# A change to a kernel

A Trainium2 kernel in raw Bass. Each change is traced through the code before it is run; then its result is given, and at the end why.

## The inputs

From the reference program:

~~~python
D_MODEL = 1024
BATCH = 1
SEQ = 2048
DEPTH = 1
HEAD_DIM = 64
ATTN_WIDTH = D_MODEL // 2
N_HEADS = ATTN_WIDTH // HEAD_DIM
N_KV_HEADS = 2
KV_GROUP = N_HEADS // N_KV_HEADS
KV_WIDTH = N_KV_HEADS * HEAD_DIM
WINDOW = 128
ATTN_BLOCK = 128
ROPE_THETA = 10000.0
NEG_INF = -1e30
LRU_WIDTH = D_MODEL - ATTN_WIDTH
LRU_BLOCKS = 8
LRU_BLOCK_DIM = LRU_WIDTH // LRU_BLOCKS
CONV_WIDTH = 4
LRU_C = 8.0
MIX_WIDTH = ATTN_WIDTH + LRU_WIDTH
IN_WIDTH = ATTN_WIDTH + 2 * KV_WIDTH + 2 * LRU_WIDTH
N_EXPERTS = 64
TOP_K = 8
N_GROUPS = 8
TOPK_GROUPS = 4
D_EXPERT = D_MODEL // 4
ROUTED_SCALE = 2.5
MOE_BLOCK = 128
ALPHA = (2.0 * DEPTH) ** 0.25
BETA = (8.0 * DEPTH) ** -0.25
NORM_EPS = 1e-5
kernel_name = "hymba_swa_rglru_moe_deepnorm"
_drawn_inputs = setup_inputs
def setup_inputs(seed: int = 0) -> dict:
    key = jax.random.key(seed)
    ks = jax.random.split(key, 32)
    L = DEPTH
    f32 = jnp.float32
    def nrm(k, shape, scale):
        return jax.random.normal(k, shape, f32) * scale
    u = jax.random.uniform(ks[8], (L, LRU_WIDTH), f32, minval=0.9, maxval=0.999)
    s = u ** (1.0 / LRU_C)
    lam = jnp.log(s) - jnp.log1p(-s)
    return {
        "x": nrm(ks[0], (BATCH, SEQ, D_MODEL), 1.0),
        "w_in": nrm(ks[1], (L, D_MODEL, IN_WIDTH), D_MODEL ** -0.5),
        "conv_w": nrm(ks[2], (L, CONV_WIDTH, LRU_WIDTH), CONV_WIDTH ** -0.5),
        "conv_b": nrm(ks[3], (L, LRU_WIDTH), 0.02),
        "w_rg": nrm(ks[4], (L, LRU_BLOCKS, LRU_BLOCK_DIM, LRU_BLOCK_DIM), LRU_BLOCK_DIM ** -0.5),
        "b_rg": nrm(ks[5], (L, LRU_WIDTH), 0.02),
        "w_ig": nrm(ks[6], (L, LRU_BLOCKS, LRU_BLOCK_DIM, LRU_BLOCK_DIM), LRU_BLOCK_DIM ** -0.5),
        "b_ig": nrm(ks[7], (L, LRU_WIDTH), 0.02),
        "lam": lam,
        "sinks": nrm(ks[9], (L, N_HEADS), 0.5),
        "g_attn": 1.0 + nrm(ks[10], (L, ATTN_WIDTH), 0.02),
        "g_lru": 1.0 + nrm(ks[11], (L, LRU_WIDTH), 0.02),
        "w_out": nrm(ks[12], (L, MIX_WIDTH, D_MODEL), MIX_WIDTH ** -0.5 * BETA),
        "ln1_g": 1.0 + nrm(ks[13], (L, D_MODEL), 0.02),
        "ln1_b": nrm(ks[14], (L, D_MODEL), 0.02),
        "w_router": nrm(ks[15], (L, D_MODEL, N_EXPERTS), D_MODEL ** -0.5),
        "e_bias": nrm(ks[16], (L, N_EXPERTS), 0.01),
        "w_gate": nrm(ks[17], (L, N_EXPERTS, D_MODEL, D_EXPERT), D_MODEL ** -0.5),
        "w_up": nrm(ks[18], (L, N_EXPERTS, D_MODEL, D_EXPERT), D_MODEL ** -0.5),
        "w_down": nrm(ks[19], (L, N_EXPERTS, D_EXPERT, D_MODEL), D_EXPERT ** -0.5 * BETA),
        "ws_gate": nrm(ks[20], (L, D_MODEL, D_EXPERT), D_MODEL ** -0.5),
        "ws_up": nrm(ks[21], (L, D_MODEL, D_EXPERT), D_MODEL ** -0.5),
        "ws_down": nrm(ks[22], (L, D_EXPERT, D_MODEL), D_EXPERT ** -0.5 * BETA),
        "ln2_g": 1.0 + nrm(ks[23], (L, D_MODEL), 0.02),
        "ln2_b": nrm(ks[24], (L, D_MODEL), 0.02),
    }
def setup_inputs(seed=0):
    import zlib
    import numpy as np
    out = dict(_drawn_inputs(seed))
    spreads = {}
    factors = {'b_rg': 4.924, 'b_ig': 4.215, 'sinks': 4.88, 'ln2_g': 2.912, 'ln2_b': 2.849}
    for name, (base, spread) in spreads.items():
        noise = np.random.default_rng([zlib.crc32(name.encode()), seed]).standard_normal(out[name].shape)
        drawn = base * np.exp(spread * noise) if base else spread * noise
        out[name] = __import__('jax').numpy.asarray(drawn.astype(out[name].dtype))
    for name, factor in factors.items():
        out[name] = (out[name] * factor).astype(out[name].dtype)
    return out
~~~

## The kernel

This version passes the check below. Parts that the changes do not touch are left out, as marked.

~~~python
from contextlib import ExitStack
import numpy as np
import concourse.bass as bass
from concourse import mybir
P = 128
D = 1024
SEQ = 2048
TILES = SEQ // P
KC = D // P
HD = 64
HEADS = 8
KVH = 2
# ... lines 13 to 21 left out
EXPERTS = 64
TOP_K = 8
EGROUPS = 8
EG_SIZE = EXPERTS // EGROUPS
TOPK_GROUPS = 4
FE = 256
ROUTED_SCALE = 2.5
BLOCKS = SEQ * TOP_K // P + EXPERTS
ROW_W = D + EXPERTS
ROWS = SEQ + P
ALPHA = 2.0 ** 0.25
EPS = 1e-5
NEG = -1e30
# ... lines 35 to 46 left out
AX = mybir.AxisListType
class Marks:
    def __init__(self, sem, per_turn, lead=0):
        self.sem, self.per_turn, self.lead = sem, per_turn, lead
    def wait(self, eng, turn, count):
        eng.wait_ge(self.sem, turn * self.per_turn + (count + self.lead))
def carry_wait(eng, passed):
    eng.sem_inc(passed, 1)
class Bank:
    def __init__(self, ctx, nc, name, shape, uses, sem, lead=0):
        self.tile = ctx.enter_context(nc.psum_tensor(name, shape, F))
        self.full = Marks(sem(name + "_full").sem, uses, lead)
        self.done = Marks(sem(name + "_done").sem, uses, lead)
# ... lines 60 to 67 left out
def bcast(ap, axis, n):
    pairs = [list(x) for x in ap.ap]
    pairs.insert(axis, [0, n])
    return bass.AP(tensor=ap.tensor, offset=ap.offset, ap=pairs)
def mixer(nc, passed, x, w_in, conv_w, conv_b, w_rg, b_rg, w_ig, b_ig, lam, sinks, g_attn, g_lru,
          ident_h, cos_h, sin_h, mask_h, maskf_h, mixed, ssa, ssl):
    spent = []
    with ExitStack() as ctx:
        def sb(name, shape, dt=F):
            return ctx.enter_context(nc.sbuf_tensor(name, shape, dt))
        def sem(name, per_turn=1):
            spent.append(nc.alloc_semaphore(name=name))
            return Marks(spent[-1], per_turn)
# ... lines 81 to 89 left out
        wr = sb("wr", [P, LC, P])
        wi = sb("wi", [P, LC, P])
        ident = sb("ident", [P, P])
# ... lines 93 to 95 left out
        low = sb("low", [P, P], I32)
# ... lines 97 to 100 left out
        sp = sb("sp", [P, 8, LC])
        nsink = sb("nsink", [P, HEADS])
        first = sb("first", [P, GROUPS])
# ... lines 104 to 111 left out
        V = sb("V", [P, GROUP + 1, P])
        S = sb("S", [P, HEADS, P])
# ... lines 114 to 117 left out
        mx, nm, ds, es, den, dtot, rden = (small[:, i, :] for i in range(7))
# ... lines 119 to 130 left out
        last = GROUP - 1
# ... lines 132 to 135 left out
        psT = [Bank(ctx, nc, f"psT{i}", [P, 8, P], 8, sem, GROUP // 2) for i in range(2)]
# ... lines 137 to 141 left out
        consts_in = sem("consts_in", 0)
# ... lines 143 to 165 left out
        ring = sem("ring", 2)
# ... lines 167 to 204 left out
            def load_x(t, g):
                b, u = T[f"x{t}"]
                b.wait_full(sp_, g, u)
                carry_wait(sp_, passed)
                with sp_.If(g < GROUPS - 1):
                    row = nc.s_assert_within(((g + 2) & (GROUPS - 1)) * GT + t * P, 0, SEQ - P,
                                             skip_runtime_bounds_check_because="the group's number is masked")
                    sp_.dma_start(xs[t][:], x[0, bass.ds(row, P), :]).then_inc(x_in[t].sem, 16)
                with sp_.Else():
                    sp_.nop()
# ... lines 215 to 666 left out
class Step:
    def __init__(self, turn, k):
        self.n, self.turn, self.slot = turn * 2 + k, turn + k // 2, k % 2
    def next(self):
        return Step(self.turn, 1) if self.slot == 0 else Step(self.turn, 2)
    def wait(self, eng, sem, behind=0, per=1, of=None):
        eng.wait_ge(sem, (self.n + 1 - behind) * per + ((of - per) if of else 0))
    def wait_two_behind(self, eng, sem):
        if not (isinstance(self.n, int) and self.n == 0):
            eng.wait_ge(sem, self.n - 1)
    def wait_slot(self, eng, sems, behind=0, per=1):
        eng.wait_ge(sems[self.slot], (self.turn + 1 - behind) * per)
def nothing(s):
    pass
def two_deep(eng, steps, head, tail):
# ... lines 682 to 689 left out
    for f in heads:
        f(Step(0, 0))
    with eng.Fori(0, steps // 2 - 1) as i:
        for k in range(2):
            both(Step(i, k + 1), Step(i, k))
    last = steps // 2 - 1
    both(Step(last, 1), Step(last, 0))
    for f in tails:
        f(Step(last, 1))
def loads_ahead(eng, steps, load, store, last_store=None):
    load(Step(0, 0))
    with eng.Fori(0, steps // 2 - 2) as i:
        for k in range(2):
            load(Step(i, k + 1))
            store(Step(i, k))
    turn = steps // 2 - 2
    load(Step(turn, 1))
# ... lines 707 to 713 stand in the diff
        def ps(name, shape):
            return ctx.enter_context(nc.psum_tensor(name, shape, F))
        def sem(name):
            return ctx.enter_context(nc.semaphore(name))
        wo = raw_gu[:].rearrange("p s k n -> p (s k n)").rearrange("p (k n) -> p k n", n=D)
        wo_hi = sb("wo_hi", [P, KC, D], FR)
        wo_lo = sb("wo_lo", [P, KC, D], FR)
        wr = sb("wrouter", [P, KC, EXPERTS])
        ident = sb("ident2", [P, P])
# ... lines 723 to 729 stand in the diff
        mT = [sb(f"mT{i}", [P, KC, P]) for i in range(2)]
# ... lines 731 to 767 stand in the diff
        mlo_s = sem("mlo_s")
# ... lines 769 to 823 stand in the diff
            nc.gpsimd.memset(nhalf[:], -0.5).then_inc(consts_set, 1)
# ... lines 825 to 841 stand in the diff
                act.dma_start(wr[:], w_router[0].rearrange("(k p) n -> p k n", p=P)).then_inc(consts_in, 16)
                act.dma_start(ident[:], ident_h).then_inc(consts_in, 16)
# ... lines 844 to 1009 stand in the diff
        def ps(name, shape):
            return ctx.enter_context(nc.psum_tensor(name, shape, F))
        def sem(name):
            return ctx.enter_context(nc.semaphore(name))
        BF = mybir.dt.bfloat16
        s_gu = sb("s_gu", [P, 2, KC, 2 * FE], FR)
        s_d = sb("s_d", [P, 2, FE // P, D], FR)
# ... lines 1017 to 1021 left out
        ident = sb("ident3", [P, P])
# ... lines 1023 to 1044 left out
        hT = [sb(f"hT4_{i}", [P, KC, P]) for i in range(2)]
# ... lines 1046 to 1054 left out
        OB = [sb(f"OB{i}", [P, TOP_K, BLOCKS], FR) for i in range(2)]
# ... lines 1056 to 1064 left out
        consts_in = sem("consts3_in")
# ... lines 1066 to 1098 left out
        def _(sp):
# ... lines 1100 to 1104 left out
            def load_h(n):
# ... lines 1106 to 1108 left out
                sp.dma_start(h[n % 2][:], htab[n * P:(n + 1) * P, 0:D]).then_inc(h_in[n % 2], 16)
            def store(n):
                sp.wait_ge(out_s, n + 1)
                sp.dma_start(acc[n * P:(n + 1) * P, :], out[n % 2][:]).then_inc(acc_out[n % 2], 16)
            load_hT(0)
            sp.dma_start(trif[:], tri_h[:, 0, :]).then_inc(consts_in, 16)
            sp.dma_start(token[:], token_h).then_inc(consts_in, 16)
            sp.dma_start(ident[:], ident_h).then_inc(consts_in, 16)
# ... lines 1117 to 1119 left out
            sp.dma_start(htab[SEQ:ROWS, :].rearrange("p (a b) -> p a b", b=EXPERTS),
                         bcast(zeros, 1, ROW_W // EXPERTS)).then_inc(pads_out, 16)
            sp.dma_start(acc[SEQ:ROWS, :].rearrange("p (a b) -> p a b", b=EXPERTS),
                         bcast(zeros, 1, D // EXPERTS)).then_inc(pads_out, 16)
            prefetch_first(sp)
            load_hT(2)
            load_hT(3)
            sp.wait_ge(shared_hi_s, PIECES)
            sp.wait_ge(shared_lo_s, PIECES)
            prefetch_second(sp)
            for n in range(TILES):
                store(n)
                if n + 2 < TILES:
                    load_h(n + 2)
                if n + 4 < TILES:
# ... lines 1135 to 1140 stand in the diff
            for n, (raw, hi, lo) in enumerate(gu_pieces + d_pieces):
                pool.wait_ge(shared_hi_s, n + 1)
                nc.gpsimd.tensor_tensor(lo, raw, hi, ALU.subtract).then_inc(shared_lo_s, 1)
            pool.wait_ge(shared_lo_s, PIECES)
        @block.scalar
        def _(act):
            act.dma_start(iota[:], bcast(iota_h, 0, P)).then_inc(late_in, 16)
            act.dma_start(blockno[:], blockno_h).then_inc(late_in, 16)
            act.dma_start(pad[:], pad_h).then_inc(late_in, 16)
            nc.scalar.activation(cumb[:], cum[:], ACT.Copy).then_inc(cast_s, 1)
            def high(n):
                act.wait_ge(hT_in[n % 2], 16 * (n // 2 + 1))
                if n >= 2:
                    act.wait_ge(gu_s, n - 1)
                nc.scalar.activation(hT_hi[n % 2][:], hT[n % 2][:], ACT.Copy).then_inc(hThi_s, 1)
# ... lines 1156 to 1160 left out
            def high_HT(n):
# ... lines 1162 to 1164 left out
                nc.scalar.activation(HT_hi[:], psH[:, 0:FE].rearrange("p (a b) -> p a b", a=2), ACT.Copy).then_inc(HThi_s, 1)
# ... lines 1166 to 1180 left out
        def _(dve):
            done = [0]
            def link(ins):
                done[0] += 1
                ins.then_inc(seq, 1)
                dve.wait_ge(seq, done[0])
            def low(n):
                dve.wait_ge(hThi_s, n + 1)
                nc.vector.tensor_tensor(hT_lo[n % 2][:], hT[n % 2][:], hT_hi[n % 2][:], ALU.subtract).then_inc(hTlo_s, 1)
# ... lines 1190 to 1377 left out
        def sb(name, shape, dt=F):
            return ctx.enter_context(nc.sbuf_tensor(name, shape, dt))
        def ps(name, shape):
            return ctx.enter_context(nc.psum_tensor(name, shape, F))
        def sem(name):
            return ctx.enter_context(nc.semaphore(name))
        HALF = KC // 2
# ... lines 1385 to 1388 left out
        ident = sb("ident5", [P, P])
# ... lines 1390 to 1398 left out
        gi = [sb(f"gi{i}", [P, 1], I32) for i in range(2)]
# ... lines 1400 to 1409 left out
        turned = [sem(f"turned{i}") for i in range(2)]
# ... lines 1411 to 1439 left out
            def next(self):
                return within((self.word >> NEXT_BIT) & (EXPERTS - 1), 0, EXPERTS - 1)
# ... lines 1442 to 1531 left out
            def high(src, dst, done):
                carry_wait(act, passed)
                nc.scalar.activation(dst, src, ACT.Copy).then_inc(done, 1)
# ... lines 1535 to 1587 left out
            def low(n, src, hi, dst):
                nc.vector.tensor_tensor(dst, src, hi, ALU.subtract).then_inc(dlo_s if n == 2 else gulo_s, 1)
# ... lines 1590 to 1731 left out
def final_norm(nc, passed, ln2_g, ln2_b, acc, out):
    PAIRS = TILES // 2
    with ExitStack() as ctx:
        def sb(name, shape, dt=F):
            return ctx.enter_context(nc.sbuf_tensor(name, shape, dt))
        def sem(name):
            return ctx.enter_context(nc.semaphore(name))
        gain = sb("gain6", [P, D])
        bias = sb("bias6", [P, D])
        nhalf = sb("nhalf6", [P, 1])
# ... lines 1742 to 1744 left out
        st = sb("st6", [P, 2, 6])
        mv = sb("mv6", [P, PAIRS, 2])
# ... lines 1747 to 1750 left out
        ve = sb("ve6", [P, TILES])
        rstd = sb("rstd6", [P, TILES])
        nmr = sb("nmr6", [P, TILES])
# ... lines 1754 to 1760 left out
        stat_s = sem("stat6_s")
# ... lines 1762 to 1767 left out
        zn_s = sem("zn6_s")
        zg_s = sem("zg6_s")
# ... lines 1770 to 1786 left out
            def link(ins):
                done[0] += 1
                ins.then_inc(small_s, 1)
                pool.wait_ge(small_s, done[0])
            def factors(t, mean, ready):
                link(nc.gpsimd.tensor_tensor(rstd[:, t:t + 1], ve[:, t:t + 1], nhalf[:], ALU.pow))
                nc.gpsimd.tensor_tensor(nmr[:, t:t + 1], mean, rstd[:, t:t + 1], ALU.mult).then_inc(ready, 1)
# ... lines 1794 to 1819 left out
        def _(act):
# ... lines 1821 to 1833 left out
            def normalise(t):
                act.wait_ge((even_s, odd_s)[t % 2], t // 2 + 1)
                nc.scalar.activation(o[:, t, :], z[:, t, :], ACT.Identity, scale=rstd[:, t:t + 1],
                                     bias=nmr[:, t:t + 1]).then_inc(zn_s, 1)
# ... lines 1838 to 1875 left out
def decoder_layer(nc, x, w_in, conv_w, conv_b, w_rg, b_rg, w_ig, b_ig, lam, sinks, g_attn, g_lru, w_out,
                  ln1_g, ln1_b, w_router, e_bias, w_gate, w_up, w_down, ws_gate, ws_up, ws_down, ln2_g, ln2_b,
                  ident_h, cos_h, sin_h, mask_h, maskf_h, before_h, tri_h, token_h, blockno_h, iota_h, pad_h, out):
    mixed = nc.dram_tensor("mixed", [TILES, P, KC, P], F).ap()
    htab = nc.dram_tensor("htab", [ROWS, ROW_W], F).ap()
    hT_d = nc.dram_tensor("hT_d", [TILES, P, KC, P], F).ap()
    acc = nc.dram_tensor("acc", [ROWS, D], F).ap()
    with ExitStack() as ctx:
        def sb(name, shape, dt=F):
            return ctx.enter_context(nc.sbuf_tensor(name, shape, dt))
        ssa = sb("ssa", [P, TILES])
        ssl = sb("ssl", [P, TILES])
        idx = sb("idx", [P, WORDS], I32)
        table = sb("table", [1, WORDS + W_SLOTS + EXPERTS], I32)
        n_turns = sb("n_turns", [1, 1], I32)
        passed = ctx.enter_context(nc.semaphore("passed"))
        spent = mixer(nc, passed, x, w_in, conv_w, conv_b, w_rg, b_rg, w_ig, b_ig, lam, sinks, g_attn, g_lru,
              ident_h, cos_h, sin_h, mask_h, maskf_h, mixed, ssa, ssl)
        raw_gu = sb("raw_gu", [P, W_SLOTS, KC, 2 * FE])
        raw_d = sb("raw_d", [P, W_SLOTS, FE // P, D])
        loaded = [ctx.enter_context(nc.semaphore(n)) for n in ("gate_in", "up_in", "down_in")]
# ... lines 1897 to 1902 stand in the diff
            load_expert(eng, w_gate, w_up, w_down, 0, 0, raw_gu, raw_d, loaded)
        def prefetch_second(eng):
            for sm in loaded:
                eng.wait_ge(sm, 16)
            load_expert(eng, w_gate, w_up, w_down, 1, 1, raw_gu, raw_d, loaded)
        with ExitStack() as routing:
            def sbr(name, shape):
                return routing.enter_context(nc.sbuf_tensor(name, shape, F))
            mask = sbr("mask", [P, TILES, EXPERTS])
            cum = sbr("cum", [P, TILES + 1, EXPERTS])
            dpf = sbr("dpf", [P, TILES, TOP_K])
# ... lines 1914 to 1922 stand in the diff
    f = np.float32
    inv = (10000.0 ** (-np.arange(0, HD, 2) / HD)).astype(f)
    ang = np.arange(SEQ, dtype=f)[:, None] * inv[None, :]
    i = np.arange(P)
    low = i[None, :] <= i[:, None]
    g = np.arange(EGROUPS)
    return {
# ... lines 1930 to 1932 left out
        "mask_h": low.astype(np.int32),
        "maskf_h": np.stack([low.T, ~low.T], 1).astype(f),
# ... lines 1935 to 1941 left out
_INS = ["x", "w_in", "conv_w", "conv_b", "w_rg", "b_rg", "w_ig", "b_ig", "lam", "sinks", "g_attn", "g_lru", "w_out",
        "ln1_g", "ln1_b", "w_router", "e_bias", "w_gate", "w_up", "w_down", "ws_gate", "ws_up", "ws_down",
        "ln2_g", "ln2_b"]
_OUTS = [((1, SEQ, D), "float32")]
def kernel(**inputs):
# ... lines 1947 to 1953 left out
    for name in _INS + list(consts):
        a = _np.ascontiguousarray(inputs[name] if name in inputs else consts[name])
        arrays[f"in_{name}_dram"] = a
        args.append(nc.dram_tensor(f"in_{name}_dram", a.shape, _mybir.dt.from_np(a.dtype), kind="ExternalInput").ap())
    for i, (shape, dtype) in enumerate(_OUTS):
        dt = _mybir.dt.from_np(_np.dtype(dtype))
        args.append(nc.dram_tensor(f"out_{i}_dram", shape, dt, kind="ExternalOutput").ap())
# ... lines 1961 to 1964 left out
~~~

## The check

Each version is built for the chip and then run in the instruction-level simulator with its race detector on. The run must end, and the outputs must be finite and agree with the reference within bounds. A version can fail by a data race, a semaphore race, a deadlock, NaN or inf, wrong values, a read of memory that it has not written, or a refusal by the build. The simulator fills memory that was never written with NaN and refuses most reads of bytes that still belong to an earlier tile. The race detector takes semaphore waits and drains, with what follows from them, as order. Queue order serves between TensorE's matmuls and transposes, except in the row-tile case below; on another engine it does not order a compute instruction's write after an earlier compute instruction's read, whatever the distance. It also counts as data races, when nothing orders them, two engines on one PSUM bank and 32-partition quadrant, reads included; two matmuls from different row tiles of one tiling mode into one bank and quadrant; and two Pool instructions in which different Q7 cores both read or both write the same 16 partitions, the cores being counted from each operand's start partition. A wait on an engine's compute instruction covers its earlier compute instructions. Most reads of SBUF or PSUM bytes last written under another tensor's name are refused, padding included.

## Change 1, to the kernel above

~~~diff
--- before.py
+++ after.py
@@ -707,7 +707,9 @@
     for n in range(4):
         (store if n < 2 or last_store is None else last_store)(Step(turn, n))
 def output_and_route(nc, passed, x, w_out, ln1_g, ln1_b, w_router, e_bias, ident_h, before_h, mixed, ssa, ssl,
-                     htab, hT_d, mask, cum, raw_gu, prefetch, row_out, hT_out, spent):
+                     htab, hT_d, mask, cum, raw_gu, prefetch, row_out, hT_out, wt_out, spent):
+    HALF = KC // 2
+    routes = [(t, 2) for t in range(0, TILES - 2, 2)] + [(TILES - 2, 1), (TILES - 1, 1)]
     with ExitStack() as ctx:
         def sb(name, shape, dt=F):
             return ctx.enter_context(nc.sbuf_tensor(name, shape, dt))
@@ -723,7 +725,7 @@
         before = sb("before", [P, EGROUPS, EGROUPS])
         gain = sb("gain1", [P, D])
         bias = sb("bias1", [P, D])
-        ebias = sb("ebias", [P, EXPERTS])
+        ebias = sb("ebias", [P, 2, EXPERTS])
         rms = sb("rms", [P, 2, TILES])
         eps = sb("eps2", [P, 1])
         nhalf = sb("nhalf2", [P, 1])
@@ -731,37 +733,34 @@
         xt = [sb(f"xt{i}", [P, D]) for i in range(2)]
         mT_hi = [sb(f"mT_hi{i}", [P, KC, P], FR) for i in range(2)]
         mT_lo = [sb(f"mT_lo{i}", [P, KC, P], FR) for i in range(2)]
-        xa = sb("xa", [P, D])
         z = sb("z", [P, D])
-        zn = sb("zn", [P, D])
-        row = [sb(f"row{i}", [P, ROW_W]) for i in range(2)]
+        h = [sb(f"h2_{i}", [P, D]) for i in range(2)]
         hT = [sb(f"hT{i}", [P, KC, P]) for i in range(2)]
         st = sb("st", [P, 2, 6])
         mv = sb("mv", [P, 2])
         ve = sb("ve", [P, 1])
         rstd = sb("rstd", [P, 1])
-        nmr = sb("nmr", [P, 1])
-        sc = sb("sc", [P, EXPERTS])
-        sel = sb("sel", [P, EXPERTS])
-        g8 = sb("g8", [P, EGROUPS, 8])
-        gs = sb("gs", [P, EGROUPS])
-        c1 = sb("c1", [P, EGROUPS, EGROUPS])
-        c2 = sb("c2", [P, EGROUPS, EGROUPS])
-        grank = sb("grank", [P, EGROUPS])
-        gm = sb("gm", [P, EGROUPS])
-        gneg = sb("gneg", [P, EGROUPS])
-        msel = sb("msel", [P, EXPERTS])
-        rep = sb("rep", [P, EXPERTS])
-        top = sb("top", [P, 8])
-        wts = sb("wts", [P, EXPERTS])
-        wsum = sb("wsum", [P, 1])
-        wrec = sb("wrec", [P, 1])
+        sc = [sb(f"sc{i}", [P, 2, EXPERTS]) for i in range(2)]
+        sel = sb("sel", [P, 2 * EGROUPS, 2, EG_SIZE])
+        pairs = sb("pairs", [P, 2 * EGROUPS, EG_SIZE // 2, EG_SIZE])
+        gs = sb("gs", [P, 2, EGROUPS])
+        c1 = sb("c1", [P, 2, EGROUPS, EGROUPS])
+        c2 = sb("c2", [P, 2, EGROUPS, EGROUPS])
+        grank = sb("grank", [P, 2 * EGROUPS])
+        gneg = sb("gneg", [P, 2 * EGROUPS])
+        msel = sb("msel", [P, 2, EXPERTS])
+        rep = sb("rep", [P, 2, EXPERTS])
+        top = sb("top", [P, 2, 8])
+        wts = sb("wts", [P, 2, EXPERTS])
+        wsum = sb("wsum", [P, 2])
+        wrec = sb("wrec", [P, 2])
+        wrow = [sb(f"wrow{i}", [P, 2, EXPERTS]) for i in range(2)]
         psA = ps("psA", [P, 2, 512])
         psL = ps("psL", [P, 2, 512])
         psT = ps("psT_2", [P, KC, P])
         psR = ps("psR", [P, 512])
         consts_in = sem("consts2_in")
-        wo_in = [sem(f"wo_in{i}") for i in range(KC // 2)]
+        wo_in = [sem(f"wo_in{i}") for i in range(HALF)]
         wohi_s = sem("wohi_s")
         wolo_s = sem("wolo_s")
         mhi_s = sem("mhi_s")
@@ -769,55 +768,71 @@
         consts_set = sem("consts2_set")
         mixed_in = [sem(f"mixed_in{i}") for i in range(2)]
         xt_in = [sem(f"xt_in{i}") for i in range(2)]
-        proj_s = sem("proj_s")
+        projA_s = sem("projA_s")
+        projL_s = sem("projL_s")
         xa_s = sem("xa_s")
-        z_s = sem("z_s")
+        z1_s = sem("z1_s")
+        z2_s = sem("z2_s")
         stat_s = sem("stat_s")
-        pool_s = sem("pool_s")
-        nmr_s = sem("nmr_s")
-        zn_s = sem("zn_s")
+        ve_s = sem("ve_s")
+        rstd_s = sem("rstd_s")
+        zg_s = sem("zg_s")
         h_s = sem("h_s")
         hTps_s = sem("hTps_s")
         hT_s = sem("hT_s")
         logit_s = sem("logit_s")
         sc_s = sem("sc_s")
-        topk_s = sem("topk_s")
-        w_s = sem("w_s")
-        z1_s = sem("z1_s")
-        zg_s = sem("zg_s")
+        chain_s = sem("chain_s")
         wt_s = sem("wt_s")
-        TOPK_STEPS = 15
+        used_s = sem("used_s")
         block = ctx.enter_context(nc.Block())
         @block.sync
         def _(sp):
-            def load_wo(h):
-                sp.dma_start(wo[:, 2 * h:2 * h + 2, :],
-                             w_out[0, 2 * h * P:(2 * h + 2) * P, :].rearrange("(k p) n -> p k n", p=P)).then_inc(wo_in[h], 16)
+            def load_wo(q):
+                sp.dma_start(wo[:, 2 * q:2 * q + 2, :],
+                             w_out[0, 2 * q * P:(2 * q + 2) * P, :].rearrange("(k p) n -> p k n", p=P)).then_inc(wo_in[q], 16)
+            def load_mixed(n):
+                if n >= 2:
+                    sp.wait_ge(mlo_s, n - 1)
+                sp.dma_start(mT[n % 2][:], mixed[n]).then_inc(mixed_in[n % 2], 16)
+            def load_x(n):
+                if n >= 2:
+                    sp.wait_ge(z1_s, n - 1)
+                sp.dma_start(xt[n % 2][:], x[0, n * P:(n + 1) * P, :]).then_inc(xt_in[n % 2], 16)
+            def store_h(n):
+                sp.wait_ge(h_s, n + 1)
+                sp.dma_start(htab[n * P:(n + 1) * P, 0:D], h[n % 2][:]).then_inc(row_out[n % 2], 16)
+            def store_hT(n):
+                sp.wait_ge(hT_s, n + 1)
+                sp.dma_start(hT_d[n], hT[n % 2][:]).then_inc(hT_out[n % 2], 16)
+            def store_weights(r):
+                t, w = routes[r]
+                sp.wait_ge(wt_s, r + 1)
+                sp.dma_start(htab[t * P:(t + w) * P, D:ROW_W].rearrange("(t p) e -> p t e", p=P),
+                             wrow[r % 2][:, 0:w, :]).then_inc(wt_out[r % 2], 16)
             load_wo(0)
-            sp.dma_start(mT[0][:], mixed[0]).then_inc(mixed_in[0], 16)
-            for h in range(1, KC // 2):
-                load_wo(h)
-            sp.dma_start(xt[0][:], x[0, 0:P, :]).then_inc(xt_in[0], 16)
-            sp.dma_start(mT[1][:], mixed[1]).then_inc(mixed_in[1], 16)
-            sp.dma_start(xt[1][:], x[0, P:2 * P, :]).then_inc(xt_in[1], 16)
-            def stores(s):
-                s.wait(sp, w_s)
-                carry_wait(sp, passed)
-                sp.dma_start(htab[bass.ds(s.n * P, P), :], row[s.slot][:]).then_inc(row_out[s.slot], 16)
-                s.wait(sp, hT_s)
-                carry_wait(sp, passed)
-                sp.dma_start(hT_d[bass.ds(s.n, 1)].rearrange("a p k t -> p (a k) t"),
-                             hT[s.slot][:]).then_inc(hT_out[s.slot], 16)
-            def loads(s):
-                s.wait(sp, mlo_s)
-                carry_wait(sp, passed)
-                sp.dma_start(mT[s.slot][:], mixed[bass.ds(s.n + 2, 1)].rearrange("a p k t -> p (a k) t")).then_inc(mixed_in[s.slot], 16)
-                s.wait(sp, xa_s)
-                carry_wait(sp, passed)
-                sp.dma_start(xt[s.slot][:], x[0, bass.ds((s.n + 2) * P, P), :]).then_inc(xt_in[s.slot], 16)
+            load_mixed(0)
+            for q in range(1, HALF):
+                load_wo(q)
+            load_x(0)
+            load_mixed(1)
+            load_x(1)
             sp.wait_ge(wolo_s, KC)
             prefetch(sp)
-            loads_ahead(sp, TILES, loads, stores)
+            load_mixed(2)
+            for n in range(TILES + 1):
+                if n:
+                    store_h(n - 1)
+                if n + 3 < TILES:
+                    load_mixed(n + 3)
+                if n + 2 < TILES:
+                    load_x(n + 2)
+                if n:
+                    store_hT(n - 1)
+                if n % 2 == 0 and n >= 4:
+                    store_weights(n // 2 - 2)
+            for r in range(len(routes) - 3, len(routes)):
+                store_weights(r)
         @block.gpsimd
         def _(pool):
             nc.gpsimd.memset(eps[:], EPS).then_inc(consts_set, 1)
@@ -825,17 +840,15 @@
             nc.gpsimd.memset(cum[:, 0, :], 0.0).then_inc(consts_set, 1)
             pool.wait_ge(consts_set, 3)
             nc.clear_and_free_semaphores(spent)
-            def rsqrt(s):
-                s.wait(pool, stat_s, per=3)
-                carry_wait(pool, passed)
-                nc.gpsimd.tensor_scalar(ve[:], mv[:, 1:2], EPS, None, ALU.add).then_inc(pool_s, 1)
-                pool.wait_ge(pool_s, 2 * s.n + 1)
-                nc.gpsimd.tensor_tensor(rstd[:], ve[:], nhalf[:], ALU.pow).then_inc(pool_s, 1)
-            def low(s):
-                s.wait(pool, mhi_s)
-                carry_wait(pool, passed)
-                nc.gpsimd.tensor_tensor(mT_lo[s.slot][:], mT[s.slot][:], mT_hi[s.slot][:], ALU.subtract).then_inc(mlo_s, 1)
-            two_deep(pool, TILES, low, rsqrt)
+            for n in range(TILES):
+                pool.wait_ge(stat_s, 3 * n + 3)
+                if n:
+                    pool.wait_ge(rstd_s, n)
+                nc.gpsimd.tensor_scalar(ve[:], mv[:, 1:2], EPS, None, ALU.add).then_inc(ve_s, 1)
+                pool.wait_ge(ve_s, n + 1)
+                if n:
+                    pool.wait_ge(h_s, n)
+                nc.gpsimd.tensor_tensor(rstd[:], ve[:], nhalf[:], ALU.pow).then_inc(rstd_s, 1)
         @block.scalar
         def _(act):
             with nc.allow_non_contiguous_dma("small constants"):
@@ -844,166 +857,223 @@
                 act.dma_start(before[:], bcast(before_h, 0, P)).then_inc(consts_in, 16)
                 act.dma_start(gain[:], bcast(ln1_g[0], 0, P)).then_inc(consts_in, 16)
                 act.dma_start(bias[:], bcast(ln1_b[0], 0, P)).then_inc(consts_in, 16)
-                act.dma_start(ebias[:], bcast(e_bias[0], 0, P)).then_inc(consts_in, 16)
+                act.dma_start(ebias[:], bcast(bcast(e_bias[0], 0, 2), 0, P)).then_inc(consts_in, 16)
             act.wait_ge(consts_set, 3)
             nc.scalar.activation(rms[:, 0, :], ssa, ACT.Sqrt, scale=1.0 / ATT, bias=eps[:]).then_inc(consts_set, 1)
             nc.scalar.activation(rms[:, 1, :], ssl, ACT.Sqrt, scale=1.0 / LRU, bias=eps[:]).then_inc(consts_set, 1)
-            def high(s):
-                s.wait_slot(act, mixed_in, per=16)
-                if not isinstance(s.n, int) or s.n >= 2:
-                    act.wait_ge(proj_s, (s.n - 1) * 2)
-                nc.scalar.activation(mT_hi[s.slot][:], mT[s.slot][:], ACT.Copy).then_inc(mhi_s, 1)
+            def high(n):
+                act.wait_ge(mixed_in[n % 2], 16 * (n // 2 + 1))
+                if n >= 2:
+                    act.wait_ge(projL_s, n - 1)
+                nc.scalar.activation(mT_hi[n % 2][:], mT[n % 2][:], ACT.Copy).then_inc(mhi_s, 1)
+            def scale_x(n):
+                act.wait_ge(xt_in[n % 2], 16 * (n // 2 + 1))
+                nc.scalar.activation(xt[n % 2][:], xt[n % 2][:], ACT.Copy, scale=ALPHA).then_inc(xa_s, 1)
+            def turned(n):
+                act.wait_ge(hTps_s, n + 1)
+                if n >= 2:
+                    act.wait_ge(hT_out[n % 2], 16 * (n // 2))
+                nc.scalar.activation(hT[n % 2][:], psT[:], ACT.Copy).then_inc(hT_s, 1)
+            def scores(n):
+                r = min(n // 2, TILES // 2 - 1) if n < TILES - 1 else len(routes) - 1
+                act.wait_ge(logit_s, n + 1)
+                if r >= 2:
+                    act.wait_ge(used_s, r - 1)
+                nc.scalar.activation(sc[r % 2][:, n - routes[r][0], :], psR[:, 0:EXPERTS], ACT.Sigmoid).then_inc(sc_s, 1)
             for c in range(KC):
                 act.wait_ge(wo_in[c // 2], 16)
                 nc.scalar.activation(wo_hi[:, c, :], wo[:, c, :], ACT.Copy).then_inc(wohi_s, 1)
                 if c == 0:
-                    high(Step(0, 0))
-            def head(s):
-                if not (isinstance(s.n, int) and s.n == TILES - 1):
-                    high(s.next())
-                s.wait_slot(act, xt_in, per=16)
-                s.wait(act, z1_s, behind=1)
-                nc.scalar.activation(xa[:], xt[s.slot][:], ACT.Copy, scale=ALPHA).then_inc(xa_s, 1)
-            def normalise(s):
-                s.wait(act, nmr_s)
-                nc.scalar.activation(zn[:], z[:], ACT.Identity, scale=rstd[:], bias=nmr[:]).then_inc(zn_s, 1)
-            def turned(s):
-                s.wait(act, hTps_s)
-                act.wait_ge(hT_out[s.slot], 16 * s.turn)
-                nc.scalar.activation(hT[s.slot][:], psT[:], ACT.Copy).then_inc(hT_s, 1)
-            def scores(s):
-                s.wait(act, logit_s)
-                s.wait(act, w_s, behind=1)
-                nc.scalar.activation(sc[:], psR[:, 0:EXPERTS], ACT.Sigmoid).then_inc(sc_s, 1)
-            two_deep(act, TILES, (head, nothing, normalise), (turned, scores))
+                    high(0)
+            scale_x(0)
+            for n in range(TILES + 1):
+                if n + 1 < TILES:
+                    high(n + 1)
+                    scale_x(n + 1)
+                if n:
+                    turned(n - 1)
+                    scores(n - 1)
         @block.vector
         def _(dve):
+            done = [0]
+            def link(ins):
+                done[0] += 1
+                ins.then_inc(chain_s, 1)
+                dve.wait_ge(chain_s, done[0])
+            def low(n):
+                dve.wait_ge(mhi_s, n + 1)
+                nc.vector.tensor_tensor(mT_lo[n % 2][:], mT[n % 2][:], mT_hi[n % 2][:], ALU.subtract).then_inc(mlo_s, 1)
+            def add_attention(n):
+                dve.wait_ge(projA_s, n + 1)
+                dve.wait_ge(xa_s, n + 1)
+                if n:
+                    dve.wait_ge(h_s, n)
+                nc.vector.scalar_tensor_tensor(out=z[:], in0=psA[:].rearrange("p a b -> p (a b)"), scalar=rms[:, 0, n:n + 1],
+                                               in1=xt[n % 2][:], op0=ALU.mult, op1=ALU.add).then_inc(z1_s, 1)
+            def add_lru(n):
+                dve.wait_ge(z1_s, n + 1)
+                dve.wait_ge(projL_s, n + 1)
+                nc.vector.scalar_tensor_tensor(out=z[:], in0=psL[:].rearrange("p a b -> p (a b)"), scalar=rms[:, 1, n:n + 1],
+                                               in1=z[:], op0=ALU.mult, op1=ALU.add).then_inc(z2_s, 1)
+            def statistics(n):
+                dve.wait_ge(z2_s, n + 1)
+                for hf in range(2):
+                    nc.vector.bn_stats(st[:, hf, :], z[:, hf * 512:(hf + 1) * 512]).then_inc(stat_s, 1)
+                dve.wait_ge(stat_s, 3 * n + 2)
+                if n:
+                    dve.wait_ge(ve_s, n)
+                nc.vector.bn_aggr(mv[:], st[:].rearrange("p a b -> p (a b)")).then_inc(stat_s, 1)
+            def centre(n):
+                dve.wait_ge(stat_s, 3 * n + 3)
+                nc.vector.scalar_tensor_tensor(out=z[:], in0=z[:], scalar=mv[:, 0:1], in1=gain[:],
+                                               op0=ALU.subtract, op1=ALU.mult).then_inc(zg_s, 1)
+            def norm(n):
+                dve.wait_ge(zg_s, n + 1)
+                dve.wait_ge(rstd_s, n + 1)
+                if n >= 2:
+                    dve.wait_ge(row_out[n % 2], 16 * (n // 2))
+                    dve.wait_ge(hTps_s, n - 1)
+                nc.vector.scalar_tensor_tensor(out=h[n % 2][:], in0=z[:], scalar=rstd[:], in1=bias[:],
+                                               op0=ALU.mult, op1=ALU.add).then_inc(h_s, 1)
+            def group_scores(r):
+                t, w = routes[r]
+                G = w * EGROUPS
+                dve.wait_ge(sc_s, t + w)
+                s = sc[r % 2][:, 0:w, :].rearrange("p t (g e) -> p (t g) e", g=EGROUPS)
+                b = ebias[:, 0:w, :].rearrange("p t (g e) -> p (t g) e", g=EGROUPS)
+                link(nc.vector.tensor_tensor(sel[:, 0:G, :, :], bcast(s, 2, 2), bcast(b, 2, 2), ALU.add))
+                first = sel[:, 0:G, 0, :]
+                partner = bass.AP(tensor=first.tensor, offset=first.offset + 1,
+                                  ap=[list(first.ap[0]), [2 * EG_SIZE, G], [1, EG_SIZE // 2], [1, EG_SIZE]])
+                link(nc.vector.tensor_tensor(pairs[:, 0:G, :, :], bcast(first, 2, EG_SIZE // 2), partner, ALU.add))
+                link(nc.vector.tensor_reduce(gs[:, 0:w, :].rearrange("p t g -> p (t g)"),
+                                             pairs[:, 0:G, :, :].rearrange("p g s e -> p g (s e)"), AX.X, ALU.max))
+            def group_order(r):
+                w = routes[r][1]
+                gj = bcast(gs[:, 0:w, :], 2, EGROUPS)
+                gi = bcast(gs[:, 0:w, :], 3, EGROUPS)
+                link(nc.vector.tensor_tensor(c2[:, 0:w], gj, gi, ALU.is_equal))
+                link(nc.vector.tensor_tensor(c2[:, 0:w], c2[:, 0:w], bcast(before[:], 1, w), ALU.mult))
+                link(nc.vector.tensor_tensor(c1[:, 0:w], gj, gi, ALU.is_gt))
+                link(nc.vector.tensor_tensor(c1[:, 0:w], c1[:, 0:w], c2[:, 0:w], ALU.add))
+            def allowed(r):
+                w = routes[r][1]
+                G = w * EGROUPS
+                link(nc.vector.tensor_reduce(grank[:, 0:G], c1[:, 0:w].rearrange("p t i j -> p (t i) j"), AX.X, ALU.add))
+                link(nc.vector.tensor_scalar(gneg[:, 0:G], grank[:, 0:G], float(TOPK_GROUPS), NEG, ALU.is_ge, ALU.mult))
+                link(nc.vector.tensor_tensor(msel[:, 0:w, :].rearrange("p t (g e) -> p (t g) e", g=EGROUPS),
+                                             sel[:, 0:G, 0, :], bcast(gneg[:, 0:G], 2, EG_SIZE), ALU.add))
+                for i in range(w):
+                    last = nc.vector.max(top[:, i, :], msel[:, i, :])
+                link(last)
+                for i in range(w):
+                    last = nc.vector.match_replace(out=rep[:, i, :], in_to_replace=top[:, i, :], in_values=msel[:, i, :],
+                                                   imm_value=4 * NEG)
+                link(last)
+            def weights(r):
+                t, w = routes[r]
+                link(nc.vector.tensor_tensor(mask[:, t:t + w, :], rep[:, 0:w, :], msel[:, 0:w, :], ALU.not_equal))
+                for i in range(w):
+                    link(nc.vector.tensor_tensor(cum[:, t + i + 1, :], cum[:, t + i, :], mask[:, t + i, :], ALU.add))
+                nc.vector.tensor_tensor(wts[:, 0:w, :], sc[r % 2][:, 0:w, :], mask[:, t:t + w, :], ALU.mult).then_inc(used_s, 1)
+                dve.wait_ge(used_s, r + 1)
+                link(nc.vector.tensor_reduce(wsum[:, 0:w], wts[:, 0:w, :], AX.X, ALU.add))
+                link(nc.vector.reciprocal(wrec[:, 0:w], wsum[:, 0:w]))
+                if r >= 2:
+                    dve.wait_ge(wt_out[r % 2], 16 * (r // 2))
+                nc.vector.scalar_tensor_tensor(out=wrow[r % 2][:, 0:w, :], in0=wts[:, 0:w, :], scalar=ROUTED_SCALE,
+                                               in1=bcast(wrec[:, 0:w], 2, EXPERTS), op0=ALU.mult, op1=ALU.mult).then_inc(wt_s, 1)
             dve.wait_ge(consts_set, 5)
             nc.vector.reciprocal(rms[:], rms[:]).then_inc(consts_set, 1)
             dve.wait_ge(consts_set, 6)
             for c in range(KC):
                 dve.wait_ge(wohi_s, c + 1)
                 nc.vector.tensor_tensor(wo_lo[:, c, :], wo[:, c, :], wo_hi[:, c, :], ALU.subtract).then_inc(wolo_s, 1)
+                if c == 1:
+                    low(0)
             dve.wait_ge(consts_in, 16 * 6)
-            def head(s):
-                s.wait(dve, proj_s, per=2, behind=0, of=1)
-                s.wait(dve, xa_s)
-                s.wait(dve, zn_s, behind=1)
-                nc.vector.scalar_tensor_tensor(out=z[:], in0=psA[:].rearrange("p a b -> p (a b)"),
-                                               scalar=rms[:, 0, bass.ds(s.n, 1)], in1=xa[:],
-                                               op0=ALU.mult, op1=ALU.add).then_inc(z1_s, 1)
-                s.wait(dve, z1_s)
-                s.wait(dve, proj_s, per=2)
-                nc.vector.scalar_tensor_tensor(out=z[:], in0=psL[:].rearrange("p a b -> p (a b)"),
-                                               scalar=rms[:, 1, bass.ds(s.n, 1)], in1=z[:],
-                                               op0=ALU.mult, op1=ALU.add).then_inc(z_s, 1)
-                s.wait(dve, z_s)
-                for h in range(2):
-                    nc.vector.bn_stats(st[:, h, :], z[:, h * 512:(h + 1) * 512]).then_inc(stat_s, 1)
-                dve.wait_ge(stat_s, 3 * s.n + 2)
-                carry_wait(dve, passed)
-                nc.vector.bn_aggr(mv[:], st[:].rearrange("p a b -> p (a b)")).then_inc(stat_s, 1)
-            def factors(s):
-                s.wait(dve, pool_s, per=2)
-                s.wait(dve, stat_s, per=3)
-                nc.vector.scalar_tensor_tensor(out=nmr[:], in0=mv[:, 0:1], scalar=-1.0, in1=rstd[:],
-                                               op0=ALU.mult, op1=ALU.mult).then_inc(nmr_s, 1)
-            def gain_bias(s):
-                s.wait(dve, zn_s)
-                dve.wait_ge(row_out[s.slot], 16 * s.turn)
-                nc.vector.tensor_tensor(row[s.slot][:, 0:D], zn[:], gain[:], ALU.mult).then_inc(zg_s, 1)
-                s.wait(dve, zg_s)
-                nc.vector.tensor_tensor(row[s.slot][:, 0:D], row[s.slot][:, 0:D], bias[:], ALU.add).then_inc(h_s, 1)
-            def chain(s, done):
-                def link(ins):
-                    nonlocal done
-                    done += 1
-                    ins.then_inc(topk_s, 1)
-                    dve.wait_ge(topk_s, s.n * TOPK_STEPS + done)
-                    return done
-                return link
-            def group_best(s):
-                link = chain(s, 0)
-                s.wait(dve, sc_s)
-                link(nc.vector.tensor_tensor(sel[:], sc[:], ebias[:], ALU.add))
-                carry_wait(dve, passed)
-                for e in range(EGROUPS):
-                    last = nc.vector.max(g8[:, e, :], sel[:, e * EG_SIZE:(e + 1) * EG_SIZE])
-                link(last)
-            def group_order(s):
-                link = chain(s, 2)
-                link(nc.vector.tensor_tensor(gs[:], g8[:, :, 0], g8[:, :, 1], ALU.add))
-                gj = bcast(gs[:], 1, EGROUPS)
-                gi = bcast(gs[:], 2, EGROUPS)
-                link(nc.vector.tensor_tensor(c2[:], gj, gi, ALU.is_equal))
-                link(nc.vector.tensor_tensor(c2[:], c2[:], before[:], ALU.mult))
-                link(nc.vector.tensor_tensor(c1[:], gj, gi, ALU.is_gt))
-                link(nc.vector.tensor_tensor(c1[:], c1[:], c2[:], ALU.add))
-            def choose(s):
-                link = chain(s, 7)
-                link(nc.vector.tensor_reduce(grank[:], c1[:], AX.X, ALU.add))
-                link(nc.vector.tensor_scalar(gm[:], grank[:], float(TOPK_GROUPS), None, ALU.is_lt))
-                link(nc.vector.tensor_scalar(gneg[:], gm[:], -NEG, NEG, ALU.mult, ALU.add))
-                link(nc.vector.tensor_tensor(msel[:].rearrange("p (g e) -> p g e", g=EGROUPS),
-                                             sel[:].rearrange("p (g e) -> p g e", g=EGROUPS),
-                                             bcast(gm[:], 2, EG_SIZE), ALU.mult))
-                link(nc.vector.tensor_tensor(msel[:].rearrange("p (g e) -> p g e", g=EGROUPS),
-                                             msel[:].rearrange("p (g e) -> p g e", g=EGROUPS),
-                                             bcast(gneg[:], 2, EG_SIZE), ALU.add))
-                carry_wait(dve, passed)
-                link(nc.vector.max(top[:], msel[:]))
-                carry_wait(dve, passed)
-                link(nc.vector.match_replace(out=rep[:], in_to_replace=top[:], in_values=msel[:], imm_value=4 * NEG))
-                m = mask[:, bass.ds(s.n, 1), :].rearrange("p a e -> p (a e)")
-                assert link(nc.vector.tensor_tensor(m, rep[:], msel[:], ALU.not_equal)) == TOPK_STEPS
-                nc.vector.tensor_tensor(cum[:, bass.ds(s.n + 1, 1), :].rearrange("p a e -> p (a e)"),
-                                        cum[:, bass.ds(s.n, 1), :].rearrange("p a e -> p (a e)"), m, ALU.add).then_inc(wt_s, 1)
-                nc.vector.tensor_tensor(wts[:], sc[:], m, ALU.mult).then_inc(wt_s, 1)
-                dve.wait_ge(wt_s, 4 * s.n + 2)
-                nc.vector.tensor_reduce(wsum[:], wts[:], AX.X, ALU.add).then_inc(wt_s, 1)
-                dve.wait_ge(wt_s, 4 * s.n + 3)
-                nc.vector.reciprocal(wrec[:], wsum[:]).then_inc(wt_s, 1)
-                dve.wait_ge(wt_s, 4 * s.n + 4)
-                nc.vector.tensor_scalar(row[s.slot][:, D:ROW_W], wts[:], wrec[:], ROUTED_SCALE,
-                                        ALU.mult, ALU.mult).then_inc(w_s, 1)
-            two_deep(dve, TILES, (head, factors, gain_bias), (group_best, group_order, choose))
+            low(1)
+            add_attention(0)
+            for n in range(1, TILES + 1):
+                r = (n - 3) // 2
+                add_lru(n - 1)
+                statistics(n - 1)
+                centre(n - 1)
+                if n >= 3:
+                    (group_scores if n % 2 else allowed)(r)
+                norm(n - 1)
+                if n + 1 < TILES:
+                    low(n + 1)
+                if n < TILES:
+                    add_attention(n)
+                if n >= 3:
+                    (group_order if n % 2 else weights)(r)
+            for r in range(len(routes) - 2, len(routes)):
+                group_scores(r)
+                group_order(r)
+                allowed(r)
+                weights(r)
         @block.tensor
         def _(pe):
-            def head(s):
-                s.wait(pe, mhi_s)
-                s.wait(pe, z1_s, behind=1)
-                pe.wait_ge(wolo_s, KC // 2)
-                half(s, psA, 0, 0)
-                half(s, psA, 0, 1).then_inc(proj_s, 1)
-                s.wait(pe, z_s, behind=1)
-                pe.wait_ge(wolo_s, KC)
-                half(s, psL, 4, 0)
-            def half(s, acc, k0, h):
-                for n, (left, right) in enumerate(((mT_hi, wo_hi), (mT_hi, wo_lo), (mT_lo, wo_hi))):
-                    if n == 2 and k0 == 0 and h == 0:
-                        s.wait(pe, mlo_s)
-                    for k in range(4):
-                        m = nc.tensor.matmul(acc[:, h, :], left[s.slot][:, k0 + k, :], right[:, k0 + k, h * 512:(h + 1) * 512],
-                                             start=(n == 0 and k == 0), stop=(n == 2 and k == 3))
+            passes = ((mT_hi, wo_hi), (mT_hi, wo_lo), (mT_lo, wo_hi))
+            def half(n, acc, k0, hf):
+                for part, (left, right) in enumerate(passes):
+                    for k in range(k0, k0 + HALF):
+                        m = nc.tensor.matmul(acc[:, hf, :], left[n % 2][:, k, :], right[:, k, hf * 512:(hf + 1) * 512],
+                                             start=(part == 0 and k == k0), stop=(part == 2 and k == k0 + HALF - 1))
                 return m
-            def last_half(s):
-                half(s, psL, 4, 1).then_inc(proj_s, 1)
-            def turn(s):
+            def attention(n):
+                pe.wait_ge(mlo_s, n + 1)
+                pe.wait_ge(z1_s, n)
+                half(n, psA, 0, 0)
+                half(n, psA, 0, 1).then_inc(projA_s, 1)
+            def lru(n, hf):
+                if hf == 0:
+                    pe.wait_ge(z2_s, n)
+                m = half(n, psL, HALF, hf)
+                if hf == 1:
+                    m.then_inc(projL_s, 1)
+            def first_tile():
+                pe.wait_ge(mhi_s, 1)
+                for part, (left, right) in enumerate(passes):
+                    for k in range(KC):
+                        acc, k0 = (psA, 0) if k < HALF else (psL, HALF)
+                        if part < 2:
+                            pe.wait_ge((wohi_s, wolo_s)[part], k + 1)
+                        else:
+                            pe.wait_ge(mlo_s, 1)
+                        for hf in range(2):
+                            m = nc.tensor.matmul(acc[:, hf, :], left[0][:, k, :], right[:, k, hf * 512:(hf + 1) * 512],
+                                                 start=(part == 0 and k == k0), stop=(part == 2 and k == k0 + HALF - 1))
+                        if part == 2 and k == HALF - 1:
+                            m.then_inc(projA_s, 1)
+                m.then_inc(projL_s, 1)
+            def turn(n):
                 pe.wait_ge(consts_in, 16 * 6)
-                s.wait(pe, h_s)
-                s.wait(pe, hT_s, behind=1)
+                pe.wait_ge(h_s, n + 1)
+                if n:
+                    pe.wait_ge(hT_s, n)
                 for k in range(KC):
-                    m = nc.tensor.transpose(psT[:, k, :], row[s.slot][:, k * P:(k + 1) * P], ident[:])
+                    m = nc.tensor.transpose(psT[:, k, :], h[n % 2][:, k * P:(k + 1) * P], ident[:])
                 m.then_inc(hTps_s, 1)
-            def route(s):
-                s.wait(pe, hT_s)
-                s.wait(pe, sc_s, behind=1)
+            def route(n):
+                pe.wait_ge(hT_s, n + 1)
+                if n:
+                    pe.wait_ge(sc_s, n)
                 for k in range(KC):
-                    m = nc.tensor.matmul(psR[:, 0:EXPERTS], hT[s.slot][:, k, :], wr[:, k, :], start=(k == 0), stop=(k == KC - 1))
+                    m = nc.tensor.matmul(psR[:, 0:EXPERTS], hT[n % 2][:, k, :], wr[:, k, :], start=(k == 0), stop=(k == KC - 1))
                 m.then_inc(logit_s, 1)
-            two_deep(pe, TILES, (head, last_half), (turn, route))
+            first_tile()
+            for n in range(1, TILES):
+                attention(n)
+                lru(n, 0)
+                turn(n - 1)
+                lru(n, 1)
+                route(n - 1)
+            turn(TILES - 1)
+            route(TILES - 1)
 def place_and_share(nc, ident_h, tri_h, token_h, blockno_h, iota_h, pad_h, mask, cum, dpf, dbf, tv, table, n_turns, idx,
-                    shared_in, raw_gu, raw_d, htab, hT_d, acc, prefetch_first, prefetch_second, row_out, hT_out):
+                    shared_in, raw_gu, raw_d, htab, hT_d, acc, prefetch_first, prefetch_second, row_out, hT_out, wt_out):
     with ExitStack() as ctx:
         def sb(name, shape, dt=F):
             return ctx.enter_context(nc.sbuf_tensor(name, shape, dt))
@@ -1135,6 +1205,7 @@
                     load_hT(n + 4)
             for k in range(2):
                 sp.wait_ge(acc_out[k], 16 * TILES // 2)
+                sp.wait_ge(wt_out[k], 16 * (TILES + 2) // 4 + 8 * (1 - k))
             sp.wait_ge(pads_out, 32)
         @block.gpsimd
         def _(pool):
@@ -1897,6 +1968,7 @@
         shared_in = ctx.enter_context(nc.semaphore("shared_in"))
         row_out = [ctx.enter_context(nc.semaphore(f"row_out{i}")) for i in range(2)]
         hT_out = [ctx.enter_context(nc.semaphore(f"hT_out{i}")) for i in range(2)]
+        wt_out = [ctx.enter_context(nc.semaphore(f"wt_out{i}")) for i in range(2)]
         def prefetch_shared(eng):
             load_expert(eng, *(w.unsqueeze(1) for w in (ws_gate, ws_up, ws_down)), 0, 1, raw_gu, raw_d, [shared_in] * 3)
         def prefetch_first(eng):
@@ -1914,9 +1986,9 @@
             dbf = sbr("dbf", [P, TILES, TOP_K])
             tv = sbr("tv", [P, TILES, TOP_K])
             output_and_route(nc, passed, x, w_out, ln1_g, ln1_b, w_router, e_bias, ident_h, before_h, mixed,
-                             ssa[:], ssl[:], htab, hT_d, mask, cum, raw_gu, prefetch_shared, row_out, hT_out, spent)
+                             ssa[:], ssl[:], htab, hT_d, mask, cum, raw_gu, prefetch_shared, row_out, hT_out, wt_out, spent)
             place_and_share(nc, ident_h, tri_h, token_h, blockno_h, iota_h, pad_h, mask, cum, dpf, dbf, tv, table, n_turns, idx,
-                            shared_in, raw_gu, raw_d, htab, hT_d, acc, prefetch_first, prefetch_second, row_out, hT_out)
+                            shared_in, raw_gu, raw_d, htab, hT_d, acc, prefetch_first, prefetch_second, row_out, hT_out, wt_out)
         experts(nc, passed, w_gate, w_up, w_down, ident_h, htab, acc, table, n_turns, idx, raw_gu, raw_d, loaded)
         final_norm(nc, passed, ln2_g, ln2_b, acc, out)
 def shape_constants():
~~~

### Trace

1. Hunks in the diff's order.
 - Signature: `wt_out` added. `routes` pairs tiles, with the last two single.
 - Buffers: `xa`, `zn`, `row` go. `h`, two-tile routing buffers and `wrow[0..1]` arrive.
 - Semaphores: `projA_s`, `projL_s`, `ve_s`, `rstd_s`, `chain_s`, `used_s` and others replace the old ones.
 - Sync queue: loops unrolled. `store_h`, `store_hT` and `store_weights` replace the one-row store.
 - Pool: only `ve` and `rstd` remain.
 - Scalar: `scale_x` works in place, and `scores` writes `sc[r % 2]`.
 - Vector: `low` moves here. Norm is reformed, and routing is done per route.
 - Tensor: `first_tile` interleaves psA and psL. The later order is attention, lru, turn, lru, route.
 - `place_and_share`: waits on `wt_out` at the end. `decoder_layer` allocates `wt_out`.

2. Route counts. `TILES` is 2048 / 128 = 16. `range(0, TILES - 2, 2)` gives t = 0, 2, ..., 12, which is seven pairs. With (14,1) and (15,1), `len(routes)` is 9, r = 0..8. Even r are 0, 2, 4, 6, 8 and odd r are 1, 3, 5, 7.

3. Startup. Does `load_mixed(2)` block for ever on `mlo_s` >= 1? Vector issues `low(0)` after c = 1, needing `mhi_s` 1, which Scalar gives after c = 0. It closes. `first_tile` waits for `wohi_s`, `wolo_s` and `mlo_s`, all produced without any PE result.

4. Steady state at n = 2. PE `attention(2)` needs `mlo_s` 3 and `z1_s` 2. `low(2)` and `add_attention(1)` run in Vector's trip n = 1. `lru(2,0)` needs `z2_s` 2, from `add_lru(1)`. `turn(1)` needs `h_s` 2. Scalar's `high(3)` needs `projL_s` 2, from `lru(1,1)`, which precedes these. At n = 3 `group_scores(0)` wants `sc_s` 2, from `scores(1)`, which no n = 3 Vector work holds up. No cycle is found here.

5. Buffer reuse in the norm path.
 - `mv` rewritten by `bn_aggr` while `centre` reads? `add_attention(n)` waits `h_s` n, covering the earlier centre, and `ve_s` n covers Pool.
 - `rstd` is guarded by `h_s` n, and `h` by `row_out` plus `hTps_s` n - 1.
 - `hT` against `route(n-2)`: `turn(n)` follows it on PE and Scalar waits for `hTps_s`, so it closes.
 - psA and psL are protected by `z1_s` and `z2_s` before each new matmul group. Each 512-column half is its own bank, as the Trainium skill's PSUM page sizes it.

6. The new group score. `partner` starts at offset 1 with steps 1 and 1, so its largest index in a group is 1 + 3 + 7 = 11, below the 16 written by the doubled `sel`. Distances 1..4 around a ring of eight cover every pair, so the maximum is the sum of the two best. Values and bytes hold.

7. `scores(n)` slots: n = 14 gives r = 7, column 0; n = 15 gives r = 8, column 0. `used_s` must reach 7 for r = 8, which `weights(6)` at Vector's n = 16 supplies. No stall.

8. Which route does each Vector trip finish? `r = (n - 3) // 2` gives 0 at n = 3, 4 and 6 at n = 15, 16. The tail `range(len(routes) - 2, len(routes))` does 7 and 8. Each route is written once.

9. Which routes does the sync queue store? `if n % 2 == 0 and n >= 4: store_weights(n // 2 - 2)` runs in `range(TILES + 1)`: n = 4 gives 0, n = 10 gives 3, n = 16 gives 8 - 2 = 6. The tail `range(len(routes) - 3, len(routes))` is 6, 7, 8. Route 6 is stored twice.

10. Are the two stores of route 6 ordered? The first is issued after `wt_s` >= 7. The second has the same wait, already met, and no wait on `wt_out[0]` lies between. Both write `htab[12*128:14*128, D:ROW_W]`. The Trainium skill's page on DMA says two DMAs through the same engine or queue are not ordered; only the completion semaphore gives order. Two writes to the same DRAM bytes are therefore unordered, whatever the timing. That the bytes are equal does not remove the race.

11. The same duplicate reaches SBUF. For r = 8 Vector waits `wt_out[0]` >= 16 * 4 = 64 before writing `wrow[0]`. Increments from routes 0, 2, 4 give 48; the next 16 may come from either store of route 6, or a mixture of their engine increments. The wait does not cover both, so the second store's read of `wrow[0]` is unordered with Vector's write. That wait is also one that different increments can meet.

12. The closing waits. `16 * (TILES + 2) // 4 + 8 * (1 - k)` is 72 + 8 = 80 for k = 0 and 72 for k = 1. `wt_out[0]` ends at 6 * 16 = 96. `wt_out[1]` receives routes 1, 3, 5, 7, so 64, and the duplicate is even and adds nothing. No other increment of `wt_out` is printed. The sync queue would wait for 72 for ever at the end of `place_and_share`.

13. Ranking. Two faults stand on every schedule: the unordered duplicate store in `output_and_route`, and the unreachable count in the next phase. The duplicate is met earlier, and two DMA writes with no wait between them are a data race. If the detector credits order between DMAs on one queue and joins all increments seen, the hang would be the first report. The forecast is a data race, with the hang as the close alternative.

Verdict before the run: it fails with a data race (chance of passing: 2 in 100).

### Result

The version failed with a data race.

~~~text
RaceCondition: Single-core race (core 0)
WRITE(htab) without proper synchronization with prior op WRITE(htab) that updates wt_out0 to 64, but this WRITE only waited on wt_out0 >= 48. Both are SDMA packets (numbered per (queue, engine) ring, over the whole run, in the order their producers registered them): prior is packets on HWDGE queue of SP (qSPDynamicHW) engines 0,1,2,3,4,5,6,7,8,9,10,11,12,13,14,15 (#148 on engine 0); current is packets on HWDGE queue of SP (qSPDynamicHW) engines 0,1,2,3,4,5,6,7,8,9,10,11,12,13,14,15 (#149 on engine 0): same ring (engine 0), but no packet from #148 up to (not including) #149 carries DMB or WB, a [cut]
Prior Instruction I-1778 :  SP DMACopy wait:S[wt_s]>=7 out=[dt.float32@htab_set+1672192:[[1088, 128], [139264, 2], [1, 64]]] in=[dt.float32@wrow0_set:[[128, 128], [64, 2], [1, 64]]] queue=qSPDynamicHW mode=Copy oob_is_err=True cce_op=AluOpType.bypass single_packet=False ant_dge_precooked=True  update:S[wt_out0]+=16
Current Instruction I-1780 :  SP DMACopy wait:S[wt_s]>=7 out=[dt.float32@htab_set+1672192:[[1088, 128], [139264, 2], [1, 64]]] in=[dt.float32@wrow0_set:[[128, 128], [64, 2], [1, 64]]] queue=qSPDynamicHW mode=Copy oob_is_err=True cce_op=AluOpType.bypass single_packet=False ant_dge_precooked=True  update:S[wt_out0]+=16
~~~

## Trying a fix

Steps 9 and 10 found it: I-1778 and I-1780 are both `store_weights(6)`, at offset 1672192 = 12 * 128 * 1088 + 1024, from `wrow0`. The tail must begin at route 7. Step 12's count of 72 for `wt_out[1]` must become 64, while `wt_out[0]` keeps 80.

~~~diff
--- before.py
+++ after.py
@@ -832,5 +832,5 @@
                 if n % 2 == 0 and n >= 4:
                     store_weights(n // 2 - 2)
-            for r in range(len(routes) - 3, len(routes)):
+            for r in range(len(routes) - 2, len(routes)):
                 store_weights(r)
         @block.gpsimd
@@ -1206,5 +1206,5 @@
             for k in range(2):
                 sp.wait_ge(acc_out[k], 16 * TILES // 2)
-                sp.wait_ge(wt_out[k], 16 * (TILES + 2) // 4 + 8 * (1 - k))
+                sp.wait_ge(wt_out[k], 16 * ((TILES // 2 + 2 - k) // 2))
             sp.wait_ge(pads_out, 32)
         @block.gpsimd
~~~

Routes 0 to 6 leave in the loop and 7 and 8 in the tail, each once. Route 8's wait for 64 then counts exactly routes 0, 2, 4 and 6. The closing waits become 80 and 64, the totals of five and four stores. The remaining risk is reuse of `wrow` bytes by the next phase before its late wait, or a fault in the reordered norm and routing that the race hid. Neither shows in the printed order. Chance of passing: 85 in 100.

The patched version passed the check.

The run confirms that the patched version passes, with both hunks in; it was not run on a chip. The patch cures the fault: each route is stored once, and no wait is added. The `wt_out` count hunk was not run alone, so it rests on the arithmetic of five and four stores. The forecast's worry over reuse of `wrow` bytes raised no report.

## Why change 1 failed

The rule that decides the case is on the Trainium skill's DMA page: neither a queue nor a ring orders one DMA's write after another's; a wait for the first one's full completion count does. Before the change `loads_ahead` issued each tile's whole row once, weights included, to rows of its own, so no two stores shared bytes. The second fault's rule is that a wait for at least a count is met only if the increments of that slot reach it.

On a chip the doubled write of equal bytes is harmless alone. But Vector's wait for 64 before route 8 can be met by a mixture of both copies' engine increments, as the DMA page warns for DMAs sharing a semaphore. The late copy could then carry route 8's weights into tile 12's rows: possible harm, not run.

The trace in hindsight. The forecast was right, by the real cause. Steps 9 and 10 decided it, and both hold. The recount of step 12 holds too: the closing waits ask 80 and 72, while `wt_out[0]` ends at 96 and `wt_out[1]` at 64, so the second wait could never be met (not run; the race stopped the version first). The result settles step 13's doubt: the detector grants no order to these two DMAs' writes on one ring. Step 11's hazard on `wrow[0]` was not run.

To carry over. When a loop of stores is unrolled into a main loop and a tail, list the indices that each issues, check that each occurs once, or that a wait for the first store's full count stands before a second store to the same bytes, and recount every completion wait, per slot, against the stores that increment it.
